# A change to a kernel

A Trainium2 kernel in raw Bass. Each change is traced through the code before it is run; then its result is given, and at the end why.

## The inputs

From the reference program:

~~~python
D_MODEL = 1024
BATCH = 1
SEQ = 256
DEPTH = 2
HEAD_DIM = 64
MOBA_HEADS = D_MODEL // (2 * HEAD_DIM)
MOBA_BLOCK = 256
MOBA_TOPK = 3
NSA_HEADS = D_MODEL // (2 * HEAD_DIM)
NSA_KV_GROUPS = 2
NSA_HEADS_PER_GROUP = NSA_HEADS // NSA_KV_GROUPS
NSA_CMP_BLOCK = 32
NSA_CMP_STRIDE = 16
NSA_CMP_HIDDEN = 256
NSA_SLC_BLOCK = 64
NSA_TOPN = 16
NSA_WINDOW = 512
NSA_FORCE_SCORE = 1e6
FOX_HEADS = D_MODEL // HEAD_DIM
D_FF = 4 * D_MODEL
REL_BUCKETS = 32
REL_MAX_DISTANCE = 1024
QUERY_BLOCK = 128
SEQ_ALIGN = MOBA_BLOCK
RMS_EPS = 1e-5
NEG_INF = -1e30
MOBA_W = MOBA_HEADS * HEAD_DIM
NSA_W = NSA_HEADS * HEAD_DIM
NSA_KV_W = NSA_KV_GROUPS * HEAD_DIM
EVEN_SPLITS = (MOBA_W, MOBA_W, MOBA_W, NSA_W) + (NSA_KV_W,) * 6 + (3 * NSA_HEADS,)
EVEN_IN = sum(EVEN_SPLITS)
FOX_W = FOX_HEADS * HEAD_DIM
ODD_SPLITS = (FOX_W, FOX_W, FOX_W, FOX_HEADS)
ODD_IN = sum(ODD_SPLITS)
N_BIAS_HEADS = MOBA_HEADS + NSA_HEADS
DEPTH_2 = 1
D_MIX = D_MODEL
D_POOL = D_MIX // 2
Q_BLOCK = 128
def setup_inputs(seed=0):
    out = dict(first_inputs(seed))
    for name, value in second_inputs(seed + 1).items():
        if name != "x":
            out[name + "_2"] = value
    return out
def setup_inputs(seed=0):
    import zlib
    import numpy as np
    out = dict(_drawn_inputs(seed))
    spreads = {}
    factors = {'mix_norm': 5.207,
     'cmp_pos_k': 8.0,
     'final_norm': 2.842,
     'b_ada_2': 2.908,
     'g_ffn1_2': 7.293,
     'g_mix_2': 4.866,
     'pool_scale_2': 6.509,
     'g_ffn2_2': 7.564}
    for name, (base, spread) in spreads.items():
        noise = np.random.default_rng([zlib.crc32(name.encode()), seed]).standard_normal(out[name].shape)
        drawn = base * np.exp(spread * noise) if base else spread * noise
        out[name] = jnp.asarray(drawn.astype(out[name].dtype))
    for name, factor in factors.items():
        out[name] = (out[name] * factor).astype(out[name].dtype)
    return out
~~~

## The kernel

This version passes the check below. Parts that the changes do not touch are left out, as marked.

~~~python
from contextlib import ExitStack
from functools import partial
import numpy as np
import concourse.bass as bass
from concourse import mybir
F32 = mybir.dt.float32
F32R = mybir.dt.float32r
ALU = mybir.AluOpType
ACT = mybir.ActivationFunctionType
AX_X = mybir.AxisListType.X
P = 128
T = 256
TT = T // P
D = 1024
KT = D // P
HD = 64
# ... lines 17 to 19 left out
RING = 4
# ... lines 21 to 50 left out
VW = {"even": 12 * HD, "fox": 16 * HD, "dil": 8 * HD}
# ... lines 52 to 56 left out
CMP_COL = 2 * N_HEADS
class Tick:
    def __init__(self, tag, j, u, part, parts):
        self.tag, self.j, self.u, self.part, self.parts = tag, j, u, part, parts
        self.s, self.t, self.pv, self.closed = [], [], [], []
# ... lines 62 to 65 left out
def plan(units, heads_at, lag_t=3.8, lag_pv=1.4):
# ... lines 67 to 69 left out
    for tag, j, parts, length in units:
        for part in range(2 if tag.startswith("out") and j == 2 else parts):
# ... lines 72 to 83 left out
            if len(turned) >= 2 and turned[1][0] + lag_pv <= begin:
                tick.pv += [turned.pop(0)[1], turned.pop(0)[1]]
# ... lines 86 to 91 left out
def close_tiles(ticks, first, tiles_before=0):
    for tick in ticks:
        tick.closed = [tiles_before + (i - first) // 2 for i in tick.pv if i >= first and i % 2 == 1]
    for tick, later, last in reversed(list(zip(ticks, ticks[1:], ticks[2:]))):
# ... lines 96 to 99 left out
GLU_ORDER = ([("A", 0), ("A", 1)] + [f for j in range(FF2 - 1) for f in (("G", j + 1), ("U", j + 1), ("D", j))] + [("D", FF2 - 1)])
# ... lines 101 to 116 left out
for tick_ in EVEN_TICKS:
    if NSA - 1 in tick_.pv:
# ... lines 119 to 135 left out
def build(nc, stream, ada, cols, x, c_row, rel_table, rel_pick, dil_bias, pool_mat, b_forget, final_norm, g_final, out):
    ctx = ExitStack()
    with ctx:
# ... lines 139 to 153 left out
        h = place("h", [P, TT, D])
# ... lines 155 to 173 left out
        base[0] = V_at + 6 * D * 4
        tok = place("tok", [P, TT, D], at=V_at)
        ada_raw = place("ada_raw", [P, ADA_BUFS, D], at=V_at + 2 * D * 4)
        silu_row = place("silu_row", [P, D], at=V_at + (2 + ADA_BUFS) * D * 4)
        cmpw = place("cmpw", [P, 2, UNIT], at=V_at + 2 * D * 4)
# ... lines 179 to 181 left out
        cum_early = place("cum_early", [P, 16, P], at=V_at + 2 * D * 4)
        dil_b = place("dil_b", [P, HEADS, T], at=bias_at)
        row = place("row", [P, D], at=bias_at + 2 * D * 4)
        gate_row = place("gate_row", [P, D], at=bias_at + 3 * D * 4)
# ... lines 186 to 202 left out
        vcmp = place("vcmp", [16, 2, HD])
# ... lines 204 to 207 left out
        low = place("low", [P, CMP_COL + 16])
# ... lines 209 to 235 left out
        ps = [ctx.enter_context(nc.psum_tensor(f"bank{i}", [P, 512], F32)) for i in range(8)]
        rel_dram = nc.dram_tensor("rel_scratch", (16, REL + 1), F32)
        cum_dram = nc.dram_tensor("cum_scratch", (16, T), F32)
        gate_dram = nc.dram_tensor("gate_scratch", (3, D), F32)
# ... lines 240 to 250 left out
        lo_ready = sem("lo_ready")
        unit_used = sem("unit_used")
# ... lines 253 to 350 left out
        for p in range(HEADS // 2):
            for kt_, v, br in ((4, 8, 1), (5, 10, 2)):
                for hh in (2 * p, 2 * p + 1):
                    g = hh // 4
                    heads.append((4 + hh % 4, kt_, g, HD * (v + g), partial(rel_bias, 8 + hh), 3 * hh + br, 4 + p, p % 2 == 0 and br == 1))
        for hh in range(HEADS):
            heads.append((hh // 2, hh // 2, hh % 2, HD * hh, partial(rel_bias, hh), None, hh // 2, True))
        for hh in range(2 * HEADS):
            heads.append((hh // 2, hh // 2, hh % 2, HD * hh, partial(fox_bias, hh), None, hh // 2, True))
        for hh in range(HEADS):
            heads.append((hh // 2, hh // 2, hh % 2, HD * hh, partial(dil_bias_of, hh), None, hh // 2, True))
# ... lines 362 to 398 left out
        def scaled_parts(name, t):
            if name == "mix0":
                return [("dve", 512), ("dve", D)]
            if t == 0 and name in SHIFTS:
                return [("dve", 512), ("act", 768), ("act", D)]
            if t == 1 and name != "last":
                return [("act", 256), ("act", 512), ("dve", D)]
            return [("act", 256), ("act", 512), ("act", D)]
# ... lines 407 to 443 left out
        def _(sp):
            sp.dma_start(h[:, 0, :], x[0:P, :]).then_inc(x_landed[0], 16)
            sp.dma_start(h[:, 1, :], x[P:T, :]).then_inc(x_landed[1], 16)
            for u in range(N_UNITS):
                if u >= RING:
                    sp.wait_ge(unit_used, u - RING + 1)
                for part in range(2):
                    part_ = slice(HALF * part, HALF * part + HALF)
# ... lines 452 to 461 left out
            for t in range(TT):
                for k in range(2):
                    quarter = slice(512 + 256 * k, 768 + 256 * k)
# ... lines 465 to 471 left out
        def _(pool):
            def zeros(tiles, before):
                pool.memset(k_lo2[HD:P, tiles, 0, :].bitcast(F32), 0.0).then_inc(zeros_ready, 1)
                pool.wait_ge(zeros_ready, before + 1)
                pool.memset(k_lo2[0:HD, tiles, 1, :].bitcast(F32), 0.0).then_inc(zeros_ready, 1)
# ... lines 477 to 485 left out
            def mask(c):
                pool.wait_ge(cum_landed[c], 16)
                four = slice(4 * c, 4 * c + 4)
                tri = pc_("tri", P).unsqueeze(1).to_broadcast([P, 4, P])
                pool.tensor_tensor(cum_early[:, four, :], cum_row[:, four, 0:P], tri, ALU.add).then_inc(masked, 1)
                pool.tensor_tensor(cum_row[:, four, P:T], cum_row[:, four, P:T], tri, ALU.add).then_inc(masked, 1)
# ... lines 492 to 504 left out
            def store_gate(j):
                pool.wait_ge(gain_ready, j + 1)
                pool.dma_start(bass.AP(gate_dram, j * D, [[KT, P], [1, KT]]), gatec[:, KT * j:KT * j + KT]).then_inc(gate_stored, 16)
            def gate_rows(j):
                pool.wait_ge(gate_stored, 16 * j + 16)
                pool.dma_start(gate_row[:, :], bass.AP(gate_dram, j * D, [[0, P], [1, D]])).then_inc(gate_landed, 16)
# ... lines 511 to 517 left out
            zeros(slice(0, 6), 0)
# ... lines 519 to 521 left out
            pool.wait_ge(unit_used, 3)
            pool.dma_start(rel_band[:, HEADS:16, :], bass.AP(rel_dram, HEADS * (REL + 1), [[1, P], [REL + 1, HEADS], [1, T]])).then_inc(rel_landed[0], 16)
            pool.wait_ge(unit_used, FIRST["kskw"])
# ... lines 525 to 527 left out
            zeros(slice(6, 8), 2)
            pool.wait_ge(unit_used, FIRST["mlp0"] + 3)
# ... lines 530 to 537 left out
            def forget_gates(c):
                if c > 0:
                    pool.wait_ge(unit_used, FIRST["qk_fox"] + c - 1)
# ... lines 541 to 553 left out
            pool.wait_ge(unit_used, FIRST["mlp1"] + 3)
# ... lines 555 to 562 left out
            pool.wait_ge(unit_used, FIRST["glu0"] + 3)
# ... lines 564 to 577 left out
            pool.wait_ge(unit_used, FIRST["glu1"] + 3)
            gate_rows(2)
        @block.scalar
        def _(act):
# ... lines 582 to 590 left out
            def round_half():
                if halves[0] < 2 * N_UNITS:
# ... lines 593 to 596 left out
                    part_ = slice(HALF * part, HALF * part + HALF)
# ... lines 598 to 602 left out
            def square_half(name, t, k):
# ... lines 604 to 608 left out
                half = slice(512 * k, 512 * k + 512)
# ... lines 610 to 626 left out
            def turned(name, t, gain, shift=None, chunks=(0, 1, 2, 3)):
                m = TURN[name] + 4 * t
                ts = slice(t * P, (t + 1) * P)
# ... lines 630 to 700 left out
            def stack(key):
                bank, keys, tile = STACKS[key]
                act.wait_ge(unit_used, FIRST[key[0]] + key[1] + 1)
# ... lines 704 to 708 left out
                for b in range(2):
                    src = ps[bank][HD * b:HD * b + HD, :].rearrange("p (a b) -> p a b", a=2)
                    for half in ((b, 1 - b) if keys else (b,)):
                        ins = nc.scalar.activation(two[HD * half:HD * half + HD, tile:tile + 2, b, :], src, ACT.Copy,
                                                   scale=1.0 if keys else -0.125)
                    ins.then_inc(feat_hi, 1)
            def pairs(v):
                act.wait_ge(unit_used, FIRST["kcvc"] + 1)
                for g in range(2):
                    src = ps[4][HD * g:HD * g + HD, v * T:(v + 1) * T]
                    nc.scalar.activation(pair[0:HD, v, g, :], src, ACT.Copy)
                    ins = nc.scalar.activation(pair[HD:P, v, g, 0:T - 1], src[:, 1:T], ACT.Copy)
                ins.then_inc(pairs_taken, 1)
            def values(kind, which):
                act.wait_ge(unit_used, FIRST[V_PHASE[kind]] + 4)
                for t, bank, w, c0 in [value_moves(kind)[k] for k in which]:
                    nc.scalar.activation(v_cols(kind, t, c0, w), ps[bank][:, 0:w], ACT.Copy).then_inc(values_act, 1)
            def mixer(kind, ticks, extras):
                prev = None
                for tick in ticks:
# ... lines 729 to 740 left out
                    for i in tick.s:
# ... lines 742 to 744 left out
                        for t, lo, hi in ((1, 0, 256), (0, 256, 384)):
                            kk = 2 * i + t
                            ins = nc.scalar.activation(prob[:, i % 4, lo:hi], logit[:, i % 2, lo:hi], ACT.Exp, scale=-1.0,
                                                       bias=low[:, kk:kk + 1], accum_out=den[:, kk:kk + 1])
                        ins.then_inc(probs_ready, 1)
                    extras(tick)
# ... lines 751 to 759 left out
            def begin(name, gated=False):
                u0 = FIRST[name]
                width = T if gated else 2 * T
                for t in range(TT):
                    if t == 0:
                        act.wait_ge(rows_done, BEGIN[name] + 1)
                    else:
                        act.wait_ge(unit_used, u0 + 2)
                    nc.scalar.activation(hid_act[:, 1 + t, 0:width], ps[BEGIN_BANKS[t]][:, 0:width],
# ... lines 769 to 774 left out
            def rests(slot, banks, done, first_halves, units):
                for nt, bank in enumerate(banks):
                    if nt == 0:
                        act.wait_ge(half_done, first_halves)
                    else:
                        act.wait_ge(unit_used, units)
# ... lines 781 to 851 left out
            def even_extras(tick):
                if tick.at("kcvc", 0, 0):
                    act.wait_ge(unit_used, FIRST["v_even"] + 4)
# ... lines 855 to 910 left out
            def dil_extras(tick):
                if tick.at("uv_dil", 2, 1):
                    nc.scalar.activation(stat[:, 10, :], stat[:, 9, :], ACT.Exp)
                if tick.at("qk_dil", 0, 0):
                    act.wait_ge(unit_used, FIRST["uv_dil"] + 4)
# ... lines 916 to 935 left out
            for t in range(TT):
# ... lines 937 to 939 left out
                for k in range(2):
                    quarter = slice(256 * k, 256 * k + 256)
                    nc.scalar.activation(tok[:, t, quarter], ada_raw[:, t, quarter], ACT.Copy, scale=stat[:, 7, t:t + 1]).then_inc(out_ready_act, 1)
                for k in range(2):
                    quarter = slice(256 * k, 256 * k + 256)
# ... lines 945 to 947 left out
        def _(dve):
# ... lines 949 to 954 left out
            def rest_half():
                if halves[0] < 2 * N_UNITS:
                    u, part = halves[0] // 2, halves[0] % 2
                    dve.wait_ge(hi_ready, halves[0] + 1)
                    part_ = slice(HALF * part, HALF * part + HALF)
# ... lines 960 to 965 left out
            def add(name, sums, gate, t, k):
                if (t, k) == (1, 1):
                    dve.wait_ge(unit_used, FIRST[sums] + dict(PHASES)[sums])
                else:
                    dve.wait_ge(sums_done, SUMS[sums] + 2 * t + k + 1)
                half = slice(512 * k, 512 * k + 512)
# ... lines 972 to 1001 left out
            def weigh(t, k):
                half = slice(512 * k, 512 * k + 512)
# ... lines 1004 to 1042 left out
            def turned(name, t, gain, shift=None, chunks=(0, 1, 2, 3), shifts=True):
                ts = slice(t * P, (t + 1) * P)
# ... lines 1045 to 1114 left out
            def stack(key, halves_=(0, 1)):
                bank, keys, tile = STACKS[key]
                for b in halves_:
                    dve.wait_ge(feat_hi, 2 * STACK_NO[key] + b + 1)
                    rows_ = slice(HD * b, HD * b + HD)
                    src = ps[bank][rows_, :].rearrange("p (a b) -> p a b", a=2)
                    hi = (k_two if keys else q_two)[rows_, tile:tile + 2, b, :]
                    dst = k_lo2[rows_, tile:tile + 2, b, :] if keys else q_two[HD * (1 - b):HD * (1 - b) + HD, tile:tile + 2, b, :]
# ... lines 1123 to 1125 left out
            def values(kind, which):
                dve.wait_ge(unit_used, FIRST[V_PHASE[kind]] + 4)
                for t, bank, w, c0 in [value_moves(kind)[k] for k in which]:
                    nc.vector.tensor_copy(v_cols(kind, t, c0, w), ps[bank][:, 0:w]).then_inc(values_dve, 1)
            def mixer(kind, ticks, extras):
                prev = None
                for tick in ticks:
                    for i in tick.s:
# ... lines 1134 to 1137 left out
                        for t, lo, hi in ((1, 0, 256), (0, 256, 384)):
                            kk = 2 * i + t
                            ins = nc.vector.tensor_tensor_reduce(
                                logit[:, i % 2, lo:hi], ps[BANK_S][:, lo:hi], bias(t),
                                1.0, 4 * BIG, ALU.add, ALU.min, low[:, kk:kk + 1])
# ... lines 1143 to 1159 left out
                    extras(tick)
# ... lines 1161 to 1167 left out
            def sums(to, slot, banks, taken, before, done):
                for nt, bank in enumerate(banks):
# ... lines 1170 to 1177 left out
            def last_norm(t, k):
                half = slice(512 * k, 512 * k + 512)
                nc.vector.scalar_tensor_tensor(out=h[:, t, half], in0=h[:, t, half], scalar=fin[:, t, 13:14], in1=row[:, half],
                                               op0=ALU.mult, op1=ALU.mult).then_inc(h_final, 1)
            def gains(names):
                for name in names:
                    j = ("gf1", "gmix", "gf2").index(name)
                    g = gainc[:, KT * j:KT * j + KT]
                    cols_ = slice(3 * j * KT, 3 * j * KT + 3 * KT)
# ... lines 1187 to 1199 left out
            def begin(name, gated=False):
                for t in range(TT):
                    dve.wait_ge(row_act, 2 * BEGIN[name] + t + 1)
                    rows_ = hid_act[:, 1 + t, 0:(T if gated else 2 * T)]
                    nc.vector.tensor_tensor(rows_, rows_, ps[BEGIN_BANKS[t]][:, T:2 * T] if gated else rows_, ALU.mult).then_inc(hid_rows, 1)
# ... lines 1205 to 1209 left out
            def mlp(name):
                u0, x0 = FIRST[name], act_feat_before[name]
                begin(name)
                for n, (kind, j) in enumerate(MLP_ORDER[:-1]):
                    if n >= 2:
                        advance(u0 + n + 3)
                    if kind == "F":
                        x = x0 + j
                        if j >= 3:
                            dve.wait_ge(act_feat, x - 2)
                            dve.wait_ge(unit_used, u0 + MLP_ORDER.index(("R", j - 3)) + 1)
# ... lines 1221 to 1230 left out
            def glu(name):
                u0, x0 = FIRST[name], act_feat_before[name]
                begin(name, True)
                for n, (kind, j) in enumerate(GLU_ORDER[:-1]):
# ... lines 1235 to 1238 left out
                    if kind == "U":
# ... lines 1240 to 1244 left out
                        if j >= 3:
                            dve.wait_ge(unit_used, u0 + GLU_ORDER.index(("D", j - 3)) + 1)
# ... lines 1247 to 1260 left out
            chain(nc.vector.tensor_tensor_reduce(tok[:, 0, 512:D], h[:, 0, 512:D], h[:, 0, 512:D], 1.0 / D, 0.0, ALU.mult, ALU.add,
# ... lines 1262 to 1282 left out
            def even_extras(tick):
# ... lines 1284 to 1327 left out
                if tick.at("km0", 0, 3):
# ... lines 1329 to 1332 left out
                    lo_ = low[:, CMP_COL:CMP_COL + 16]
# ... lines 1334 to 1406 left out
            def scale_out(t):
                for k in range(2):
                    quarter = slice(512 + 256 * k, 768 + 256 * k)
# ... lines 1410 to 1412 left out
                add("last", "glu1", gate_row, t, 0)
                add("last", "glu1", gate_row, t, 1)
                gain_out(t)
                inverse_root("last", t)
                dve.wait_ge(inv_ready, NORM["last"] + t + 1)
                scale_out(t)
        @block.tensor
        def _(pe):
            def three(dst, l_hi, l_lo, r_hi, r_lo, start, stop):
                nc.tensor.matmul(dst, l_hi, r_lo, start=start, stop=False)
                nc.tensor.matmul(dst, l_lo, r_hi, start=False, stop=False)
                return nc.tensor.matmul(dst, l_hi, r_hi, start=False, stop=stop)
            def wait_weights(u, part):
                pe.wait_ge(lo_ready, 2 * u + part + 1)
            def feature_part(u, bank, part, parts):
                wh = w_hi[:, u % RING, :].rearrange("p (k c) -> p k c", k=KT)
                wl = w_lo[:, u % RING, :].rearrange("p (k c) -> p k c", k=KT)
                n = KT // max(parts, 2)
                for first in range(KT * part // parts, KT * (part + 1) // parts, n):
                    if first % 4 == 0:
                        wait_weights(u, first // 4)
                    for nt in range(2):
                        for k in range(first, first + n):
                            cols_ = slice(nt * P, nt * P + P)
                            ins = three(ps[bank][:, nt * T:(nt + 1) * T], wh[:, k, cols_], wl[:, k, cols_],
                                        a_hi[:, k, :], a_lo[:, k, :], k == 0 and nt == 0, k == KT - 1 and nt == 1)
                if part == parts - 1:
                    ins.then_inc(unit_used, 1)
            def wide_part(u, bank, nt):
                wh = w_hi[:, u % RING, :].rearrange("p (k c) -> p k c", k=KT)
                wl = w_lo[:, u % RING, :].rearrange("p (k c) -> p k c", k=KT)
                cols_ = slice(nt * P, nt * P + P)
                for half in range(2):
                    pe.wait_ge(hi_ready, 2 * u + half + 1)
                    for k in range(4 * half, 4 * half + 4):
                        nc.tensor.matmul(ps[bank][:, 0:2 * T], wh[:, k, cols_], a_two[:, :, k, :], start=k == 0, stop=False)
                for half in range(2):
                    wait_weights(u, half)
                    for k in range(4 * half, 4 * half + 4):
                        ins = nc.tensor.matmul(ps[bank][:, T:2 * T], wl[:, k, cols_], a_hi[:, k, :], start=False, stop=k == KT - 1)
                ins.then_inc(unit_used if nt else half_done, 1)
            def wide_unit(u, banks):
                for nt in range(2):
                    wide_part(u, banks[nt], nt)
            def first_rows(name, u, j, t, half, terms="hrl"):
                wh = w_hi[:, (u + j) % RING, :].rearrange("p (k c) -> p k c", k=4)
                wl = w_lo[:, (u + j) % RING, :].rearrange("p (k c) -> p k c", k=4)
                ts = slice(t * P, (t + 1) * P)
                dst = ps[BEGIN_BANKS[t]][:, :]
                if "h" in terms:
                    pe.wait_ge(hi_ready, 2 * (u + j) + half + 1)
                    pe.wait_ge(act_high, TURN[name] + 4 * t + 2 * j + half + 1)
                    for k in (2 * half, 2 * half + 1):
                        nc.tensor.matmul(dst, a_hi[:, 4 * j + k, ts], wh[:, k, :], start=j == 0 and k == 0, stop=False)
                if terms == "h":
                    return
                wait_weights(u + j, half)
                for k in (2 * half, 2 * half + 1):
                    nc.tensor.matmul(dst, a_hi[:, 4 * j + k, ts], wl[:, k, :], start=False, stop=False)
                pe.wait_ge(act_split, TURN[name] + 4 * t + 2 * j + half + 1)
                for k in (2 * half, 2 * half + 1):
                    ins = nc.tensor.matmul(dst, a_lo[:, 4 * j + k, ts], wh[:, k, :], start=False, stop=j == 1 and k == 3)
                if half == 1 and t == 1:
                    ins.then_inc(unit_used, 1)
                elif (half, j) == (1, 1):
                    ins.then_inc(rows_done, 1)
            def turn_hidden(name, t):
                pe.wait_ge(hid_rows, 2 * BEGIN[name] + t + 1)
                for n, bank in enumerate(HIDDEN_BANKS[name]):
                    for nt in range(2):
                        f = 2 * n + nt
                        ins = nc.tensor.transpose(ps[bank][:, nt * T + t * P:nt * T + t * P + P], hid_act[:, 1 + t, f * P:(f + 1) * P], ident)
                ins.then_inc(hid_turned, 1)
            def row_part(u, banks, l_hi, l_lo, width, start, stop, part, parts, by_rows=False, sums=False):
                wh = w_hi[:, u % RING, 0:2 * width].rearrange("p (k c) -> p k c", k=2)
                wl = w_lo[:, u % RING, 0:2 * width].rearrange("p (k c) -> p k c", k=2)
                four = [(t, n) for t in range(TT) for n in range(2)]
                if by_rows:
                    order = [(k, t, n) for t, n in four for k in range(2)]
                else:
                    order = [(k, t, n) for k in range(2) for t, n in four]
                if part == 0:
                    wait_weights(u, 0)
                for k, t, n in order[8 * part // parts:8 * (part + 1) // parts]:
                    if (k, t, n) == (1, 0, 0):
                        wait_weights(u, 1)
                    w = min(512, width - 512 * n)
                    sl = slice(512 * n, 512 * n + w)
                    ins = three(ps[banks[2 * t + n]][:, 0:w], l_hi(k)[:, t * P:(t + 1) * P], l_lo(k)[:, t * P:(t + 1) * P],
                                wh[:, k, sl], wl[:, k, sl], start and k == 0, stop and k == 1)
                    if sums and k == 1 and (t, n) != (1, 1):
                        ins.then_inc(sums_done, 1)
                if part == parts - 1:
                    ins.then_inc(unit_used, 1)
            def turn_rows(name, t):
                for c in range(4):
                    who, parts = scaled(name, t, c)
                    pe.wait_ge(rows_scaled if who == "dve" else rows_scaled_act, parts)
                    for k in range(2):
                        kt = 2 * c + k
                        bank, c0 = turned_at(name, t, c)
                        ins = nc.tensor.transpose(ps[bank][:, c0 + k * P:c0 + (k + 1) * P], tok[:, t, kt * P:(kt + 1) * P], ident)
                    ins.then_inc(bank_turned, 1)
            def end_stage(name, parts):
                for n in (0, 1):
                    for part in (0, 1):
                        parts(n, part)
                end_rows(name, parts)
            def end_rows(name, parts):
                parts(0, 2)
                if name == "last":
                    parts(1, 2)
                    parts(0, 3)
                else:
                    parts(0, 3)
                    parts(1, 2)
                if name in SHIFTS:
                    parts(1, 6, 8)
                    turn_rows(name, 0)
                    parts(1, 7, 8)
                    return
                if name != "last":
                    turn_rows(name, 0)
                parts(1, 3)
            def begin_hidden(name, phase):
                u = FIRST[phase]
                first_rows(name, u, 0, 0, 0)
                first_rows(name, u, 0, 0, 1)
                first_rows(name, u, 1, 0, 0)
                if name in SHIFTS:
                    first_rows(name, u, 1, 0, 1, "h")
                    turn_rows(name, 1)
                    first_rows(name, u, 1, 0, 1, "rl")
                else:
                    turn_rows(name, 1)
                    first_rows(name, u, 1, 0, 1)
                for j in range(2):
                    for half in range(2):
                        first_rows(name, u, j, 1, half)
            def opening(name, phase, j, t, k, terms="hrl", width=D):
                u = FIRST[phase] + j
                wh = w_hi[:, u % RING, 0:2 * width].rearrange("p (k c) -> p k c", k=2)
                wl = w_lo[:, u % RING, 0:2 * width].rearrange("p (k c) -> p k c", k=2)
                ts = slice(t * P, (t + 1) * P)
                for term in terms:
                    if term == "h":
                        pe.wait_ge(hi_ready, 2 * u + k + 1)
                        pe.wait_ge(act_high, split_no(name, t, j))
                    elif term == "r":
                        wait_weights(u, k)
                    else:
                        pe.wait_ge(act_split, split_no(name, t, j))
                    rows_, weights = (a_lo if term == "l" else a_hi), (wl if term == "r" else wh)
                    for n in range(2):
                        w = min(512, width - 512 * n)
                        ins = nc.tensor.matmul(ps[BANK_A[2 * t + n]][:, 0:w], rows_[:, 2 * j + k, ts], weights[:, k, 512 * n:512 * n + w],
                                               start=(j, k, term) == (0, 0, "h"), stop=False)
                return ins
            def begin_values(name, phase):
                opening(name, phase, 0, 0, 0)
                opening(name, phase, 0, 0, 1)
                opening(name, phase, 1, 0, 0)
                if name in SHIFTS:
                    opening(name, phase, 1, 0, 1, "h")
                    turn_rows(name, 1)
                    opening(name, phase, 1, 0, 1, "rl")
                else:
                    turn_rows(name, 1)
                    opening(name, phase, 1, 0, 1)
                for j in range(2):
                    opening(name, phase, j, 1, 0)
                    opening(name, phase, j, 1, 1).then_inc(unit_used, 1)
            def stacked(i):
                if i < EVEN[1]:
                    units = (2 if i < 4 else 3) if i < NSA else (5 if i < NSA + 4 else 7)
                elif i < FOX[1]:
                    units = 9 + 2 * ((i - FOX[0]) // 4)
                else:
                    units = 17 + 2 * ((i - DIL[0]) // 4)
                return 2 * units - 1 + heads[i][2]
            def scores(kind, i, first):
                qt_, kt_, b = heads[i][:3]
                if i == first:
                    pe.wait_ge(values_act, VALUES[kind][0])
                    pe.wait_ge(values_dve, VALUES[kind][1])
                    if kind == "even":
                        pe.wait_ge(gates_exp, 1)
                pe.wait_ge(feat_taken, stacked(i))
                if i >= 1:
                    pe.wait_ge(logits_ready, i)
                bank = ps[BANK_S]
                for t, lo, w in ((1, 0, 256), (0, 256, 128)):
                    qs = q_two[:, qt_, b, t * P:(t + 1) * P]
                    nc.tensor.matmul(bank[:, lo:lo + w], qs, k_two[:, kt_, b, 0:w], start=(t == 1), stop=False)
                    ins = nc.tensor.matmul(bank[:, lo:lo + w], qs, k_lo2[:, kt_, b, 0:w], start=False, stop=(t == 0))
                ins.then_inc(scores_done, 1)
            def turn_probs(j):
                pe.wait_ge(probs_scaled, j + 1)
                if j >= 1:
                    pe.wait_ge(probsT_dve if j % 2 == 0 else probsT_act, (j + 1) // 2)
                for c, src in enumerate((256, 0, 128)):
                    ins = nc.tensor.transpose(ps[BANK_PT][:, c * P:(c + 1) * P], prob[:, j % 4, src:src + P], ident)
                ins.then_inc(probsT_done, 1)
            def products(kind, i):
                ob, c0 = out_col(i)
                opens = heads[i][7]
                pe.wait_ge(probsT_act, i // 2 + 1)
                pe.wait_ge(probsT_dve, i // 2 + 1)
                if i >= NSA:
                    n = (i - NSA) // 2 if kind == "even" else (i - (FOX if kind == "fox" else DIL)[0]) // 2
                    if kind == "even":
                        pe.wait_ge(tile_split, (2, 4, 5, 6)[n])
                    elif n >= 2:
                        pe.wait_ge(tile_split, TILES_BEFORE[kind] + n - 1)
                for block, lo, hi in ((0, 0, T), (1, T, SW)):
                    for half in range(2):
                        j = i - 1 + half
                        ins = nc.tensor.matmul(ps[ob][HD * half:HD * half + HD, c0 + block * P:c0 + T], v_cols(kind, block, heads[j][3], HD),
                                               probT[:, j % TURNED, lo:hi], start=opens and block == 0, stop=i >= NSA and block == 1)
                ins.then_inc(pv_done, 1)
            OUT_TILE = {"even": (4, 6, 0, 2), "fox": (0, 2, 4, 6), "dil": (4, 6, 0, 2)}
            def out_part(kind, j, part, parts=4):
                u = FIRST["out_" + kind] + j
                m = OUT_TILE[kind][j]
                if part == 0 and kind == "dil" and j < 2:
                    pe.wait_ge(y_split, 2 if j == 0 else j + 1)
                elif part == 0:
                    pe.wait_ge(tile_split, TILES_BEFORE[kind] + 2 * ((j - 2 if kind == "dil" else j) + 1))
                if part == 0 and j == 0:
                    pe.wait_ge(feat_taken, 2 * {"even": 6, "fox": 14, "dil": 18}[kind])
                if part == 1 and j == 0:
                    pe.wait_ge(feat_taken, 2 * {"even": 7, "fox": 15, "dil": 19}[kind])
                row_part(u, BANK_B, lambda k: q_two[:, m + k, 0, :], lambda k: q_two[:, m + k, 1, :], D, j == 0, j == 3,
                         part, parts, by_rows=j >= 2, sums=j == 3)
            def value_part(name, phase, j, part, parts, width=D):
                if part == 0:
                    pe.wait_ge(act_split, split_no(name, 1, j))
                row_part(FIRST[phase] + j, BANK_A, lambda k: a_hi[:, 2 * j + k, :], lambda k: a_lo[:, 2 * j + k, :], width, False, j == 3,
                         part, parts)
            def stacked_feature(tick):
                n = STACK_NO[(tick.tag, tick.j)]
                if tick.part == 0 and n >= 2:
                    pe.wait_ge(feat_taken, 2 * (n - 1))
                feature_part(tick.u, STACKS[(tick.tag, tick.j)][0], tick.part, tick.parts)
            def mixer(kind, ticks, first, extras, unit):
                for tick in ticks:
                    for i in tick.s:
                        scores(kind, i, first)
                    for j in tick.t:
                        turn_probs(j)
                    for i in tick.pv:
                        products(kind, i)
                    extras(tick)
                    unit(tick)
            pe.wait_ge(zeros_set, 1)
            for _n in range(WARM):
                nc.tensor.matmul(ps[0][:, 0:P], probT[:, 0, 0:P], probT[:, 0, 0:P], start=True, stop=True)
            pe.wait_ge(norms_landed, 16)
            turn_rows("mix0", 0)
            first_value = partial(opening, "mix0", "v_even", width=V1W)
            turn_rows("mix0", 1)
            first_value(0, 0, 0, "h")
            first_value(0, 0, 0, "rl")
            first_value(0, 0, 1, "hlr")
            first_value(0, 1, 0, "hr")
            first_value(0, 1, 1, "hr")
            first_value(0, 1, 0, "l")
            first_value(0, 1, 1, "l").then_inc(unit_used, 1)
            for k in range(2):
                for t in range(TT):
                    ins = first_value(1, t, k)
            ins.then_inc(unit_used, 1)
            pe.wait_ge(pick_landed, 32)
            pe.wait_ge(pool_step, 1)
            nc.tensor.matmul(ps[4][0:16, 0:REL], relt[:, :], rpick[:, :], start=True, stop=True).then_inc(rel_rows, 1)
            def compressed_heads(n):
                pe.wait_ge(cprobsT_sb, 2 * n + 2)
                if n == 0:
                    pe.wait_ge(vcmp_ready, 1)
                for m in (4 + 2 * n, 5 + 2 * n):
                    for half in range(2):
                        hh = 2 * (m - 4) + half
                        ins = nc.tensor.matmul(ps[n][HD * half:HD * half + HD, m % 2 * T:m % 2 * T + T], vcmp[0:15, hh // 4, :],
                                               pcT[hh // 2][0:15, hh % 2, :], start=False, stop=m % 2 == 1)
                ins.then_inc(cpv_done, 1)
            def compress(v, half):
                if v == 1:
                    pe.wait_ge(feat_taken, 2 * STACK_NO[("nq0", 0)] + 2)
                pe.wait_ge(blocks_ready, v + 1)
                pe.wait_ge(cmp_landed[2 * v + half], 16)
                wr = cmpw[:, half, :].rearrange("p (k c) -> p k c", k=8)
                for k in range(8):
                    row_ = 32 * (k % 4)
                    ins = nc.tensor.matmul(ps[(2, 7)[v]][row_:row_ + 32, 0:256], blk[:, v, 8 * half + k, :], wr[:, k, :],
                                           start=(half == 0 and k < 4), stop=(half == 1 and k >= 4))
                ins.then_inc(cmp_used, 1)
            def even_extras(tick):
                for c, where in enumerate(CMP_AT):
                    if tick.at(*where):
                        compress(c // 2, c % 2)
                for v, where in enumerate((("qm0", 0, 0), ("km0", 0, 1))):
                    if tick.at(*where):
                        pe.wait_ge(hidden_rows, v + 1)
                        for ht in range(2):
                            ins = nc.tensor.matmul(ps[(2, 7)[v]][:, 32 * ht:32 * ht + 30], hid4[:, v, ht * P:(ht + 1) * P],
                                                   four_rows[:, 0:30], start=True, stop=True)
                        ins.then_inc(hidden_turned, 1)
                if tick.at("qm0", 0, 3):
                    pe.wait_ge(hidc_ready, 1)
                    pe.wait_ge(par_landed, 16)
                    for half in range(2):
                        for g in range(2):
                            for ht in range(2):
                                ins = nc.tensor.matmul(ps[2][HD * half:HD * half + HD, 16 * g:16 * g + 15], cw2[:, 0, ht, :],
                                                       hidc[:, 0, ht, 15 * g:15 * g + 15], start=(ht == 0), stop=(ht == 1))
                    ins.then_inc(ck_done, 1)
                if tick.at("km0", 0, 0):
                    pe.wait_ge(kc_ready, 1)
                    for g in range(2):
                        for c in range(4):
                            ins = nc.tensor.matmul(ps[2][32 * c:32 * c + 32, g * T:(g + 1) * T], kc[:, g, :, :].rearrange("p a b -> p (a b)").bitcast(F32),
                                                   q_two[:, 4 + c, g, :].bitcast(F32), start=True, stop=True)
                    ins.then_inc(crows, 1)
                if tick.at("km0", 0, 1):
                    pe.wait_ge(crows_sb, 1)
                    for g in range(2):
                        for t in range(TT):
                            ins = nc.tensor.transpose(ps[2][:, t * T + g * P:t * T + g * P + P], score_rows[:, g, t * P:(t + 1) * P], ident)
                    ins.then_inc(cscores, 1)
                if tick.at("km1", 0, 2):
                    pe.wait_ge(hidc_ready, 2)
                    for g in range(2):
                        for ht in range(2):
                            ins = nc.tensor.matmul(ps[7][0:15, 256 + HD * g:256 + HD * g + HD], hidc[:, 1, ht, 15 * g:15 * g + 15],
                                                   cw2[:, 1, ht, :], start=(ht == 0), stop=(ht == 1))
                    ins.then_inc(cv_done, 1)
                for c, where in enumerate(CT_AT):
# ... lines 1750 to 1761 left out
                if NSA - 1 in tick.pv:
# ... lines 1763 to 1776 left out
            def mlp(name, then):
                u0, x0 = FIRST[name], act_feat_before[name]
                def rows_(j, part, parts, by_rows=False):
                    if part == 0:
                        pe.wait_ge(hid_ready, (x0 + j) * 3 + 3)
                    row_part(u0 + MLP_ORDER.index(("R", j)), BANK_A, lambda k: hid_hi[:, j % 3, k * T:(k + 1) * T],
                             lambda k: hid_lo[:, j % 3, k * T:(k + 1) * T], D, j == 0, j == FF1 - 1, part, parts, by_rows, sums=j == FF1 - 1)
                begin_hidden(name, name)
                turn_hidden(name, 0)
                for n, (kind, j) in enumerate(MLP_ORDER):
# ... lines 1787 to 1793 left out
                    if kind == "R" and j < FF1 - 2:
                        rows_(j, 0, 1)
                end_stage(then, lambda n, part, parts=4: rows_(FF1 - 2 + n, part, parts, True))
            def glu(name, then):
                u0, x0 = FIRST[name], act_feat_before[name]
                def rows_(j, part, parts, by_rows=False):
                    if part == 0:
                        pe.wait_ge(hid_ready, (x0 + j) * 3 + 3)
                    row_part(u0 + GLU_ORDER.index(("D", j)), BANK_A, lambda k: hid_hi[:, j % 3, k * T:(k + 1) * T],
                             lambda k: hid_lo[:, j % 3, k * T:(k + 1) * T], D, j == 0, j == FF2 - 1, part, parts, by_rows, sums=j == FF2 - 1)
                begin_hidden("gf1" if name == "glu0" else "gf2", name)
                turn_hidden(name, 0)
                for n, (kind, j) in enumerate(GLU_ORDER):
# ... lines 1807 to 1817 left out
                    if kind == "D" and j < FF2 - 2:
                        rows_(j, 0, 1)
                end_stage(then, lambda n, part, parts=4: rows_(FF2 - 2 + n, part, parts, True))
# ... lines 1821 to 1905 left out
def lay_out(a):
# ... lines 1907 to 1909 left out
    def rows(w):
        n, width = w.shape[0] // T, w.shape[1]
        u = w.reshape(n, 2, P, width).transpose(0, 2, 1, 3).reshape(n, P, 2 * width)
        if 2 * width < UNIT:
            u = np.concatenate([u, np.zeros((n, P, UNIT - 2 * width), u.dtype)], axis=2)
# ... lines 1915 to 1922 left out
    nq = w[:, 1536:2048].reshape(D, 2, 4, HD).transpose(0, 2, 1, 3).reshape(D, 512)
    c = {n: w[:, 2048 + 128 * i:2176 + 128 * i] for i, n in enumerate(("kc", "vc", "ks", "vs", "kw", "vw"))}
    parts = [rows(np.concatenate([w[:, 1024:1536], c["vs"], c["vw"], w[:, 2816:2840]], axis=1))]
# ... lines 1926 to 1934 left out
    parts += in_order(GLU_ORDER, A=firsts(np.concatenate([a["w1_gate_2"][0][:, 0:T], a["w1_up_2"][0][:, 0:T]], axis=1)),
                      G=feats(a["w1_gate_2"][0]), U=feats(a["w1_up_2"][0]), D=rows(a["w1_down_2"][0]))
# ... lines 1937 to 1939 left out
    parts += in_order(GLU_ORDER, A=firsts(np.concatenate([a["w2_gate_2"][0][:, 0:T], a["w2_up_2"][0][:, 0:T]], axis=1)),
                      G=feats(a["w2_gate_2"][0]), U=feats(a["w2_up_2"][0]), D=rows(a["w2_down_2"][0]))
# ... lines 1942 to 1946 left out
    for n, (w, b) in enumerate(zip(a["w_ada_2"][0].T.reshape(9, D, D), a["b_ada_2"][0].reshape(9, D))):
        gate = n % 3 == 2
        ada.append(w.reshape(P, KT, D).transpose(1, 0, 2) if gate else w.reshape(KT, P, D))
        b_ada.append(b.reshape(P, KT) if gate else col(b))
    rel_pick, tri, dil, pool, row_ok = shape_constants()
    w2s = np.stack([a[n][0].reshape(2, P, HD) for n in ("cmp_k_w2", "cmp_v_w2")]).transpose(2, 0, 1, 3).reshape(P, 256)
    cols = np.concatenate([
        np.eye(P, dtype=np.float32), col(a["mix_norm"][0]), col(a["mlp_norm"][0]), col(a["mix_norm"][1]), col(a["mlp_norm"][1]),
# ... lines 1955 to 1964 left out
def kernel(**inputs):
# ... lines 1966 to 1970 left out
    out = nc.dram_tensor("out", (T, D), F32, kind="ExternalOutput").ap()
    build(nc, out=out, **args)
    r = run_bass_kernel_spmd(nc, [{"in_" + k: v for k, v in arrays.items()}], core_ids=[0])
    return r.results[0]["out"].reshape(1, T, D)
~~~

## The check

Each version is built for the chip and then run in the instruction-level simulator with its race detector on. The run must end, and the outputs must be finite and agree with the reference within bounds. A version can fail by a data race, a semaphore race, a deadlock, NaN or inf, wrong values, a read of memory that it has not written, or a refusal by the build. The simulator fills memory that was never written with NaN and refuses most reads of bytes that still belong to an earlier tile.

## Change 1, to the kernel above

~~~diff
--- before.py
+++ after.py
@@ -1493,6 +1493,22 @@
                     order = [(k, t, n) for k in range(2) for t, n in four]
                 if part == 0:
                     wait_weights(u, 0)
+                if parts == 1 and width == D:
+                    for k in range(2):
+                        if k == 1:
+                            wait_weights(u, 1)
+                        for term in range(3):
+                            rows_ = (l_hi, l_lo, l_hi)[term](k)
+                            weights = (wl, wh, wh)[term]
+                            for turn in range(2):
+                                for t, n in four:
+                                    low = n == turn
+                                    r = slice(0, HD) if low else slice(HD, P)
+                                    ins = nc.tensor.matmul(ps[banks[2 * t + n]][:, :], rows_[r, t * P:(t + 1) * P], weights[r, k, 512 * n:512 * n + 512],
+                                                           start=start and k == 0 and term == 0 and turn == 0,
+                                                           stop=stop and k == 1 and term == 2 and turn == 1)
+                    ins.then_inc(unit_used, 1)
+                    return
                 for k, t, n in order[8 * part // parts:8 * (part + 1) // parts]:
                     if (k, t, n) == (1, 0, 0):
                         wait_weights(u, 1)
~~~

### Trace

1. The diff has one hunk, inside `row_part` on TensorE. When `parts == 1 and width == D`, the twelve-matmul loop over `three` is replaced by a loop over k, three terms, two turns and the four (t, n) pairs. It touches `ps[banks[0..3]]`, the left operands `l_hi(k)`/`l_lo(k)`, the weights `wh`/`wl`, the wait on `lo_ready` through `wait_weights`, and `unit_used`. Each matmul contracts 64 partitions, 0 to 63 or 64 to 127, instead of 128.

2. Which callers enter the branch? In `mlp` and `glu`, `rows_(j, 0, 1)` runs with width D for j < FF1 - 2 or j < FF2 - 2. `end_stage` passes parts of 4 or 8, and `out_part` shows a default of 4. Calls of `value_part` lie among left-out lines. The ordinary j = 0 call in `mlp` is therefore a sure entry, given more than two hidden units.

3. Are the weights present? `part == 0` waits with `wait_weights(u, 0)`, so `lo_ready` reaches 2u + 1. At k = 1, `wait_weights(u, 1)` asks for 2u + 2. The hidden tiles are covered by `hid_ready` at (x0 + j) * 3 + 3. Operand bytes are the same as before, only taken in halves, so no new byte is read.

4. Is a shape wrong? `rows_[r, t * P:(t + 1) * P]` is [64, 128]. `weights[r, k, 512 * n:512 * n + 512]` is [64, 512]. The output is [128, 512] fp32, which is 2048 bytes, one bank. Both inputs start at partition 0 or both at 64, legal positions for 64-row tiles. The local `low` hides the SBUF tensor of that name only inside `row_part`, which does not otherwise use it.

5. Is every product counted once? For n = 0, turn 0 gives `low` True and rows 0:64; turn 1 gives rows 64:128. For n = 1, the order is opposite. Per bank and term, both halves are summed. Terms are hi x wl, lo x wh and hi x wh, as in `three`. The mathematical sum is preserved.

6. Does `start` clear a partial sum? With j = 0, k = 0, term = 0 and turn = 0, each of the four banks gets one starting matmul, its first. Turn 1 has start False and adds. With j > 0, start stays False. The stop falls on k = 1, term 2, turn 1 once per bank. The written-bits hold.

7. Are increments kept? The old code increments `unit_used` once when `part == parts - 1`; the new code does so once on the last matmul, before `return`. The skipped `sums_done` increments need `sums`, which in `mlp` and `glu` is j == FF1 - 1 or FF2 - 1; those units go through `end_stage` with four or eight parts. No count is lost.

8. Now the row tiles. Let the banks be B0 to B3, L the tile on rows 0 to 63 and H the tile on rows 64 to 127. For k = 0, term 0, turn 0: B0 L, B1 H, B2 L, B3 H. Turn 1: B0 H, B1 L, B2 H, B3 L. Term 1 turn 0 starts again: B0 L, B1 H, B2 L, B3 H. A middle trip, k = 0 term 2, has the same pattern, and the last matmul of k = 1 term 2 is B3 L.

9. Does something order B0 L and B0 H? Both write all 128 partitions of the same bank, from different row tiles of one tiling mode. No semaphore is raised or waited for between them: the only wait inside is `wait_weights(u, 1)`, on the weight split by VectorE, which says nothing about PE's own writes in this unit. The Trainium skill's PSUM page says that different row tiles may not access one PSUM bank at the same time, that the ISA does not restrict it, and that software must synchronize them.

10. Could the interleaving keep them apart? Between B0 L and B0 H stand B1 H, B2 L and B3 H. B2 L needs the low tile after B0 L, and B3 H precedes B0 H on the high tile, so about one full matmul of distance results. The TensorE page states that matmuls start and end in program order. That orders the starts and the ends, but it does not by itself say that the end of one precedes the start of the fourth following one. The separation is by timing only. A detector that works by ordering edges sees a pair in one bank with none.

11. Do neighbours of the block add another pair? Before it, `first_rows` or feature matmuls contract all 128 rows; a full-height matmul shares row groups with both tiles, so it is serial with each. At the j to j + 1 boundary, B3 L is followed by full-height feature work. Within the block the same-bank neighbours at distance four recur at every turn, 11 transitions per bank per unit.

12. Is the output release safe? `unit_used` on the last matmul covers the earlier ones, because the TensorE page has concurrent matmuls completing in program order. Weight slots are not freed early by that rule.

13. Weighing: indices, sums, flags and counts close. The fault left is the unordered writing of one bank by the row tiles 0:64 and 64:128, met at the first j = 0 hidden unit of `mlp0`, on each schedule. The doubt is whether the detector credits queue order or the staggered timing. The forecast is a PSUM conflict reported as a data race, with finite, right sums as the alternative.

Verdict before the run: it fails with a data race (chance of passing: 36 in 100).

### Result

The version failed with a data race.

~~~text
PsumBankConflict: PSUM bank conflict (core 0): PE WRITE(bank0) and the earlier PE WRITE(bank0) both use PSUM bank 0, partitions 0-31, and nothing orders them: the earlier instruction is PE instruction #1018 and engine PE is only synchronized with PE instructions through #1001. PSUM collision: two Tensor Engine matmuls from different row tiles (stationary operands at SBUF partitions 0 and 64, tiling mode 64x128) write the same PSUM bank quadrant (partitions 0-127 and 0-127) without ordering. The PE array runs different row tiles of one tiling mode concurrently; on trn2 this is NRT error 1004 (PSUM_COLLISION) at 4 or more fp32 columns per matmul and silently wrong sums at 1-2 columns.
Prior Instruction I-6992 :  PE Matmult wait:S[lo_ready]>=39 out=[dt.float32@bank0_set:[[512, 128], [1, 512]]] in=[dt.float32r@w_lo_50_set+6144:[[8192, 64], [1, 512]], dt.float32r@hid_hi_57_set:[[1536, 64], [1, 128]]] start_tensor_calc=True stop_tensor_calc=False tile_size=(64, 128) tile_position=(0, 0) 
Current Instruction I-6996 :  PE Matmult out=[dt.float32@bank0_set:[[512, 128], [1, 512]]] in=[dt.float32r@w_lo_50_set+530432:[[8192, 64], [1, 512]], dt.float32r@hid_hi_57_set+98304:[[1536, 64], [1, 128]]] start_tensor_calc=False stop_tensor_calc=False tile_size=(64, 128) tile_position=(64, 0) 
~~~

## Trying a fix

Step 9 found this fault. The message's #1018, I-6992 at `tile_position=(0, 0)`, and I-6996 at `(64, 0)` are turns 0 and 1 on bank0; PE is synchronized only through #1001. The repair must supply a completion wait or an explicit drain wherever a bank changes row tile within one tiling mode, also between units.

~~~diff
--- before.py
+++ after.py
@@ -251,4 +251,5 @@
         lo_ready = sem("lo_ready")
         unit_used = sem("unit_used")
+        row_tiles_done = sem("row_tiles_done")
         h_ready = sem("h_ready")
         gain_squared = sem("gain_squared")
@@ -1419,4 +1420,5 @@
         @block.tensor
         def _(pe):
+            tile_swaps = [0]
             def three(dst, l_hi, l_lo, r_hi, r_lo, start, stop):
                 nc.tensor.matmul(dst, l_hi, r_lo, start=start, stop=False)
@@ -1495,11 +1497,15 @@
                     wait_weights(u, 0)
                 if parts == 1 and width == D:
-                    for k in range(2):
-                        if k == 1:
-                            wait_weights(u, 1)
-                        for term in range(3):
-                            rows_ = (l_hi, l_lo, l_hi)[term](k)
-                            weights = (wl, wh, wh)[term]
-                            for turn in range(2):
+                    for turn in range(2):
+                        if turn == 1:
+                            ins.then_inc(row_tiles_done, 1)
+                            tile_swaps[0] += 1
+                            pe.wait_ge(row_tiles_done, tile_swaps[0])
+                        for k in range(2):
+                            if turn == 0 and k == 1:
+                                wait_weights(u, 1)
+                            for term in range(3):
+                                rows_ = (l_hi, l_lo, l_hi)[term](k)
+                                weights = (wl, wh, wh)[term]
                                 for t, n in four:
                                     low = n == turn
@@ -1509,4 +1515,5 @@
                                                            stop=stop and k == 1 and term == 2 and turn == 1)
                     ins.then_inc(unit_used, 1)
+                    pe.wait_ge(unit_used, u + 1)
                     return
                 for k, t, n in order[8 * part // parts:8 * (part + 1) // parts]:
~~~

With `turn` outermost, each bank keeps one row tile through six matmuls and swaps once, behind `row_tiles_done`. The wait on `unit_used` at `u + 1` orders the next unit. Start and stop still fall on each bank's first and last matmul. The risks are a deadlock if a left-out line completes units out of order, and an unseen clash of the new semaphore's name or count. Existing consumers of `unit_used` make ordered completion likely, so a pass is expected. Chance of passing: 85 in 100.

The patched version passed the check.

The run confirms that `turn` outermost, the wait on `row_tiles_done` and the wait on `unit_used` together satisfy the check; the patched version was not run on a chip. It cures the fault, and the 64-row halves stay. It gives up the overlap across the swap and at each unit's end. The `unit_used` wait, not tested alone, may be more order than needed where full-height work follows. That units complete in order rests partly on left-out lines, as the forecast said.

## Why change 1 failed

The deciding rule is on the Trainium skill's PSUM page and in the message: different row tiles of one tiling mode must not write one bank and quadrant unordered. Before the change, every product in this loop contracted 128 partitions through `three`, so this loop wrote no bank from two row tiles.

The PSUM page measured error 1004 for such writes at 4 or more columns, and these have 512. Here three other matmuls separate the pair, one on row tile L and two on row tile H, so whether the pair overlaps in time, and with it harm on a chip, is unclear (not run).

The trace in hindsight. Steps 8 and 9 decided it, and the message's pair is exactly step 8's B0 L and B0 H. Step 1 is false in "twelve-matmul loop": the old loop has 8 passes of `three`, 24 matmuls per unit, against 2 x 3 x 2 x 4 = 48 in the new branch. The patched version keeps those 48 and changes only their order and waits. Step 6's "The stop falls on k = 1, term 2, turn 1 once per bank", repeated in the try, does not hold for the `mlp` and `glu` calls: they enter the branch only for j < FF1 - 2 or j < FF2 - 2, while their `stop` needs j == FF1 - 1 or j == FF2 - 1, so there it stays False. The first result settles step 13's doubt: the checker credits neither queue order nor the spacing of step 10. Step 13's "`mlp0`" rests on left-out lines: `lo_ready` at 39 gives u = 19, but the value of `FIRST` is not printed. Step 11's boundary with "full-height feature work" also rests partly on left-out lines.

To carry over. When a change splits a matmul's contraction over different row tiles, such as partitions 0 to 63 and 64 to 127, check whether two row tiles write the same PSUM bank and quadrant with no wait on the first write's completion between them; placing other matmuls between them did not satisfy the checker here.
